# A change to a kernel

A Trainium2 kernel in raw Bass. Each change is traced through the code before it is run; then its result is given, and at the end why.

## The inputs

From the reference program:

~~~python
D_MODEL = 1024
BATCH = 1
SEQ = 256
DEPTH = 1
D_MIX = D_MODEL
D_CONV = D_MIX // 2
CONV_GROUPS = 8
D_GLA = D_MIX - D_CONV
GLA_HEADS = 4
HEAD_V = D_GLA // GLA_HEADS
HEAD_K = HEAD_V // 2
D_GLA_K = GLA_HEADS * HEAD_K
GATE_RANK = 16
GATE_NORMALIZER = 16.0
CHUNK = 64
D_FF = 2816
CONV_WIDTH = 3
EPS = 1e-6
SPLIT_SIZES = (D_CONV, D_CONV, D_CONV,
               D_GLA_K, D_GLA_K, D_GLA, D_GLA,
               GATE_RANK, GATE_RANK)
D_IN = sum(SPLIT_SIZES)
QBLK = 128
P_DIM = 256
MLA_HEADS = 8
Q_LORA = 256
KV_LORA = 128
NOPE_D = 64
ROPE_D = 32
V_D = 64
ROPE_THETA = 10000.0
ML_HEADS = 4
ML_HD = 128
ML_W = ML_HEADS * ML_HD
CONV_K = 4
MIX_W = MLA_HEADS * V_D + ML_W
IN_W = Q_LORA + KV_LORA + ROPE_D + ML_W + ML_W + ML_HEADS + ML_HEADS
N_GROUPS = 4
EXPERTS_PER_GROUP = 8
N_EXPERTS = N_GROUPS * EXPERTS_PER_GROUP
TOP_K = 2
D_EXPERT = 256
MOE_BLK = 128
_drawn_inputs = setup_inputs
def setup_inputs(seed=0):
    out = dict(first_inputs(seed))
    for name, value in second_inputs(seed + 1).items():
        if name != "x":
            out[name + "_2"] = value
    return out
def setup_inputs(seed=0):
    import zlib
    import numpy as np
    out = dict(_drawn_inputs(seed))
    spreads = {}
    factors = {'gate_bias_fwd': 2.871,
     'gate_bias_bwd': 2.804,
     'q_norm_g_2': 8.0,
     'kv_norm_g_2': 7.984,
     'conv_b_2': 3.882,
     'b_igate_2': 64.0,
     'mh_norm_g_2': 13.791,
     'ml_skip_2': 24.863,
     'b_router_group_2': 64.0,
     'b_router_expert_2': 42.057,
     'norm_ple_g_2': 64.0,
     'norm_ffn_g_2': 6.189}
    for name, (base, spread) in spreads.items():
        noise = np.random.default_rng([zlib.crc32(name.encode()), seed]).standard_normal(out[name].shape)
        drawn = base * np.exp(spread * noise) if base else spread * noise
        out[name] = jnp.asarray(drawn.astype(out[name].dtype))
    for name, factor in factors.items():
        out[name] = (out[name] * factor).astype(out[name].dtype)
    return out
~~~

## The kernel

This version passes the check below. Parts that the changes do not touch are left out, as marked.

~~~python
from contextlib import ExitStack
import numpy as np
import concourse.bass as bass
from concourse import mybir
F32 = mybir.dt.float32
F32R = mybir.dt.float32r
BF16 = mybir.dt.bfloat16
I32 = mybir.dt.int32
ALU = mybir.AluOpType
ACT = mybir.ActivationFunctionType
AX = mybir.AxisListType.X
P = 128
SEQ = 256
TB = SEQ // P
D = 1024
KD = D // P
# ... lines 17 to 19 left out
CH = 64
# ... lines 21 to 30 left out
A_SCALE = 1.0 / float(np.sqrt(NOPE + ROPE))
THETA = 10000.0
# ... lines 33 to 42 stand in the diff
def build(nc, a, out):
    with ExitStack() as ctx:
        sems = {}
        STEPS = {
            "pe_mix1": (("lr_done", 1), ("q_done", 1), ("pre_done", 2), ("k_done", 1), ("v_done", 2), ("gc_done", 2),
                        ("gv_done", 2), ("gb_done", 2), ("go_done", 2), ("scores_done", 4), ("kot_done", 2),
# ... lines 49 to 68 left out
        for group, steps in STEPS.items():
            base = 0
# ... lines 71 to 75 left out
        def sig(name):
            name = shared[name][0] if name in shared else name
            if name not in sems:
                sems[name] = ctx.enter_context(nc.semaphore(name))
            return sems[name]
        def sb(name, shape, dt=F32):
            return ctx.enter_context(nc.sbuf_tensor(name, shape, dt))
        ps = ctx.enter_context(nc.psum_tensor("ps", [P, 8, 512], F32))
        x_tok = sb("x_tok", [P, TB, D])
        hn = sb("hn", [P, TB, D])
        hT = sb("hT", [P, KD, SEQ])
        W_at = nc.sbuf_base
        W = sb("W", [P, SLOTS * UNIT])
        junk = sb("junk", [P, D])
        gbc = sb("gbc", [P, D])
        ident = sb("ident", [P, P])
        ones = sb("ones", [P, P])
# ... lines 93 to 95 left out
        prow = sb("prow", [P, P])
        par = sb("par", [P, P])
# ... lines 98 to 104 stand in the diff
            return [nc.alloc_sbuf_tensor_at(f"{name}_{part}", [P, n], F32R, offset=base + 4 * (word + k * n)).ap()
                    for k, part in enumerate(("high", "low"))]
        def slot(n):
            s = (n % SLOTS) * UNIT
            return W[:, s:s + UNIT]
# ... lines 110 to 114 left out
        off = [0]
        def take(n):
            o = off[0]
            off[0] += n
            assert off[0] <= NAR, off
            return arena[:, o:o + n]
        def v3(t, a_):
            return t.rearrange("p (a b) -> p a b", a=a_)
# ... lines 123 to 153 left out
        off[0] = 0
# ... lines 155 to 161 left out
        off[0] = 4224
# ... lines 163 to 167 left out
        brt = take(36)
        bif = take(2)
# ... lines 170 to 176 stand in the diff
        ptok = v3(take(512), 2)
        off[0] += -(arena_at // 4 + off[0]) % 8
        KEEP = off[0]
        w_up_hl = [v4(t, 4, KD) for t in split_pair("w_up", arena_at, KEEP, 4096)]
        uact_hl = [v4(t, 2, 2) for t in split_pair("uact", arena_at, KEEP + 8192, 1024)]
        hT_hl = [v3(t, KD) for t in split_pair("hT", W_at, 0, 2048)]
        w_dn_hl = [v3(t, 2) for t in split_pair("w_down", W_at, UNIT, 2048)]
# ... lines 184 to 201 left out
        off[0] = 0
# ... lines 203 to 215 left out
        mmv = v3(small[:, 18:34], 8)
        mstd = small[:, 34:42]
# ... lines 218 to 245 stand in the diff
        w_in = a["w_in"][0].rearrange("(k p) n -> p k n", p=P)
        w_out = a["w_out"][0].rearrange("(k p) n -> p k n", p=P)
# ... lines 248 to 254 left out
        w_pg = a["w_ple_gate_2"][0].rearrange("(k p) n -> p k n", p=P)
        wA = W[:, 5 * UNIT:6 * UNIT][:, 0:KD * 416].rearrange("p (k n) -> p k n", k=KD)
        PAN = [W[:, s * UNIT:(s + 1) * UNIT].rearrange("p (k n) -> p k n", k=KD) for s in range(SLOTS)]
# ... lines 258 to 270 stand in the diff
        DN = [W[:, 4 * UNIT + s * 2048:4 * UNIT + (s + 1) * 2048].rearrange("p (i n) -> p i n", i=2) for s in (0, 1)]
        KV_AT = (((3, 0), (1, 0), (3, 256)), ((0, 0), (4, 0), (0, 256)))
# ... lines 273 to 276 left out
        def _(sp):
# ... lines 278 to 280 left out
            for n, (src, width) in enumerate(dense):
                if n == 1:
                    sp.wait_ge(sig("frow_landed"), 16)
                if n >= SLOTS:
                    sp.wait_ge(sig("panel_used"), n - SLOTS + 1)
                sp.dma_start(panel(n, width), src).then_inc(sig(f"landed{n % SLOTS}"), 16)
# ... lines 287 to 290 left out
            def load_up(i, s):
                for g in range(2):
                    sp.dma_start(U[s][:, :, g, :],
                                 w_up[:, :, bass.ds(i * 256 + g * D_FF, 256)]).then_inc(sig(f"up_landed{s}"), 16)
            def load_down(i, s):
                sp.dma_start(DN[s], w_down[:, bass.ds(i * 2, 2), :]).then_inc(sig(f"down_landed{s}"), 16)
# ... lines 297 to 323 left out
            sp.dma_start(PAN[0], w_in2[:, :, C2_XM:C2_XM + 512]).then_inc(sig("xm_landed"), 16)
            sp.dma_start(PAN[1], w_in2[:, :, C2_Z:C2_Z + 512]).then_inc(sig("zw_landed"), 16)
# ... lines 326 to 328 left out
            sp.dma_start(wm[:, 1], a["w_mk_2"][0].rearrange("h d e -> d h e")).then_inc(sig("wm_landed"), 16)
            sp.dma_start(wm[:, 2], a["w_mv_2"][0].rearrange("h d e -> d h e")).then_inc(sig("wm_landed"), 16)
# ... lines 331 to 375 stand in the diff
            sp.wait_ge(sig("stored"), 32)
        @block.gpsimd
        def _(pool):
            pool.memset(ident[:], 0.0).then_inc(sig("cleared"), 1)
            pool.memset(ones[:], 1.0).then_inc(sig("cleared"), 1)
# ... lines 381 to 387 left out
            pool.affine_select(out=ident[:], in_=ident[:], compare_op=ALU.not_equal, fill=1.0, base=0,
                               pattern=[[-1, P]], channel_multiplier=1).then_inc(sig("ident_ready"), 1)
            pool.memset(rmask.rearrange("p (c t) -> p c t", t=CH)[:, :, 0:1], 0.0).then_inc(sig("rmask_ready"), 1)
            pool.affine_select(out=mask2[:, 0, :], in_=mask2[:, 0, :], compare_op=ALU.is_ge, fill=0.0, base=0,
                               pattern=[[1, P]], channel_multiplier=-1).then_inc(sig("mask_cut"), 1)
            pool.affine_select(out=mask2[:, 1, :], in_=mask2[:, 1, :], compare_op=ALU.is_ge, fill=0.0, base=0,
                               pattern=[[-1, P]], channel_multiplier=1).then_inc(sig("mask_cut"), 1)
            pool.wait_ge(sig("mask_cut"), 2)
            pool.affine_select(out=mask2[:, :, 0:CH], in_=mask2[:, :, 0:CH], compare_op=ALU.is_ge, fill=0.0,
                               base=CH - 1, pattern=[[0, 2], [0, CH]], channel_multiplier=-1).then_inc(sig("mask_cut"), 1)
            pool.affine_select(out=mask2[:, :, CH:P], in_=mask2[:, :, CH:P], compare_op=ALU.is_ge, fill=0.0,
                               base=-CH, pattern=[[0, 2], [0, CH]], channel_multiplier=1).then_inc(sig("mask_cut"), 1)
# ... lines 400 to 405 left out
            for i in range(ROPE // 2):
                inv = float(np.float32(1.0) / np.float32(np.float32(THETA) ** (np.float32(2 * i) / np.float32(ROPE))))
# ... lines 408 to 414 stand in the diff
                               pattern=[[-1, 4], [0, P]], channel_multiplier=1).then_inc(sig("const2"), 1)
            pool.wait_ge(sig("const2"), 1)
            pool.affine_select(out=cmask[:, 0:P], in_=cmask[:, 0:P], compare_op=ALU.is_ge, fill=NEG, base=0,
                               pattern=[[1, P]], channel_multiplier=-1).then_inc(sig("const2"), 1)
            pool.wait_ge(sig("const2"), 2)
            pool.affine_select(out=ustrict, in_=ustrict, compare_op=ALU.is_gt, fill=0.0, base=0,
                               pattern=[[1, P]], channel_multiplier=-1).then_inc(sig("const2"), 1)
# ... lines 422 to 444 left out
        def _(act):
            def link(ins, count=[0]):
                count[0] += 1
                ins.then_inc(sig("act_chain"), 1)
                act.wait_ge(sig("act_chain"), count[0])
            act.dma_start(prow[0:NROW, :], a["rows"]).then_inc(sig("rows_landed"), 16)
            act.dma_start(frow3, a["conv_ffn"][0].rearrange("t (r c) -> r t c", c=P)).then_inc(sig("frow_landed"), 16)
            act.dma_start(gbc[:], a["norm_mix_post"][0:1, :].broadcast_to([P, D])).then_inc(sig("gbc_landed"), 16)
# ... lines 453 to 474 left out
            act.copy(lr[0:RANK], ps[0:RANK, 2, :].rearrange("p (d t) -> p d t", d=2)).then_inc(sig("lr_ready"), 1)
# ... lines 476 to 570 left out
            for h in range(2):
                act.wait_ge(sig("xm_done"), at("xm_done", h + 1))
                act.copy(xmT[:, 2 * h:2 * h + 2, 3:259], v3(ps[:, 6 + h, :], 2)).then_inc(sig("xm_ready"), 1)
            for h in range(2):
                act.wait_ge(sig("z2_done"), at("z2_done", h + 1))
                act.activation(szT[:, 2 * h:2 * h + 2, :], v3(ps[:, 2 + h, :], 2), ACT.Silu).then_inc(sig("sz_ready"), 1)
            for h in range(M_HEADS):
                act.wait_ge(sig("conv2_done"), at("conv2_done", h + 1))
                act.activation(xcT[:, h, :], xcT[:, h, :], ACT.Silu, bias=par_c("conv_b_2", h)).then_inc(sig("xc_ready"), 1)
            for hp in range(4):
                act.wait_ge(sig("qa_done"), at("qa_done", hp + 1))
                act.copy(qTa[0:64, 2 * hp:2 * hp + 2, :], v3(ps[0:64, 2 * (hp % 2), :], 2)).then_inc(sig("qn_ready"), 1)
            for hp in range(4):
                act.wait_ge(sig("ka_done"), at("ka_done", hp + 1))
                act.copy(kTa[0:64, 2 * hp:2 * hp + 2, :], v3(ps[0:64, 4 + hp, :], 2)).then_inc(sig("kn_ready"), 1)
            for b in range(TB):
                act.wait_ge(sig("v2_done"), at("v2_done", b + 1))
                act.copy(v2[:, b, :], ps[:, b, :]).then_inc(sig("v2_ready"), 1)
            act.wait_ge(sig("ucol_ready"), at("ucol_ready", 1))
            act.activation(ufl, ufl, ACT.Exp, scale=-1.0).then_inc(sig("floor_ready"), 1)
            for h in range(2):
                act.wait_ge(sig("mq_done"), at("mq_done", h + 1))
                act.copy(mqT[:, 2 * h:2 * h + 2, :], v3(ps[:, 6 + h, :], 2)).then_inc(sig("mq_ready"), 1)
            for h in range(2):
                act.wait_ge(sig("mk_done"), at("mk_done", h + 1))
                act.mul(mkT[:, 2 * h:2 * h + 2, :], v3(ps[:, h, :], 2), float(P) ** -0.5).then_inc(sig("mk_ready"), 1)
            for b in range(TB):
                act.wait_ge(sig("mv_done"), at("mv_done", b + 1))
                act.copy(vext[:, b, :, 0:128], v3(ps[:, 3 - b, :], 4)).then_inc(sig("mv_ready"), 1)
# ... lines 600 to 602 left out
            for i in range(2 * 4 + 2):
# ... lines 604 to 611 left out
                if 1 <= i <= 8:
# ... lines 613 to 616 left out
                    act.copy(PTs[(i - 1) % 2][:, 0:n, :], v3(ps[:, 2 + (i - 1) % 2, 0:n * P], n)).then_inc(sig("PTs_ready"), 1)
                if i >= 2 and i % 2 == 1:
                    hp = (i - 2) // 2
                    act.wait_ge(sig("pv_done"), i - 1)
                    act.copy(hT[:, hp, :], ps[:, 4 + hp % 2, 0:256]).then_inc(sig("at_ready"), 1)
            for h in range(M_HEADS):
                act.activation(xcT[:, h, :], xcT[:, h, :], ACT.Copy, scale=par_c("ml_skip_2", h)).then_inc(sig("skip_ready"), 1)
# ... lines 624 to 626 left out
            act.wait_ge(sig("gsub_ready"), at("gsub_ready", 1))
            act.activation(g4[1], g4[1], ACT.Exp).then_inc(sig("rt_exp"), 1)
# ... lines 629 to 660 stand in the diff
                    act.wait_ge(sig("pg_done"), 2 * b + half + 1)
                    act.activation(sgate[:, b, 512 * half:512 * half + 512], ps[:, 4 + 2 * b + half, :],
# ... lines 663 to 665 left out
        def _(dve):
            def link(ins, count=[0]):
                count[0] += 1
                ins.then_inc(sig("dve_chain"), 1)
                dve.wait_ge(sig("dve_chain"), count[0])
# ... lines 671 to 690 left out
            def post_norm(r):
                dve.wait_ge(sig("gbc_landed"), 16 * (r + 1))
                for b in range(TB):
# ... lines 694 to 698 left out
                    dve.tensor_tensor(x_tok[:, b, :], x_tok[:, b, :], hn[:, b, :], ALU.add).then_inc(sig("x_ready"), 1)
            norm(0, "norm_mix_pre")
            for d, name in enumerate(("gate_bias_fwd", "gate_bias_bwd")):
                dve.wait_ge(sig("pre_done"), at("pre_done", d + 1))
                dve.tensor_tensor(v3(zz[:, d, :], 2), v3(ps[:, 4 + d, :], 2),
                                  par_c(name, 0, 2).unsqueeze(2).broadcast_to([P, 2, SEQ]), ALU.add).then_inc(sig("z_ready"), 1)
# ... lines 705 to 719 left out
            dve.sem_inc(sig("rest_ready"), 1)
# ... lines 721 to 732 left out
            for tap in range(3):
                for t in range(4):
                    w = par_c("conv_a", 4 * tap + t)
                    src = mT[:, t, tap:tap + 256]
                    if tap == 0:
                        ins = dve.tensor_scalar(cv[:, t, :], src, w, None, ALU.mult)
                    else:
                        ins = dve.scalar_tensor_tensor(cv[:, t, :], src, w, cv[:, t, :], ALU.mult, ALU.add)
# ... lines 741 to 758 left out
            for k in range(3):
                dve.wait_ge(sig("kv_done"), at("kv_done", 3))
                for d in range(2):
                    bank, o = KV_AT[d][k]
                    kv = v3(ps[:, bank, o:o + 256], 2)
                    if k == 0:
                        ins = dve.tensor_copy(S_st[:, 3 * d], kv)
# ... lines 766 to 909 left out
            for hp in range(4):
                dve.wait_ge(sig("qa_done"), at("qa_done", hp + 1))
                bank = 2 * (hp % 2)
# ... lines 913 to 941 left out
            for i in range(9):
# ... lines 943 to 951 left out
                if i < 8 and i % 2 == 1:
# ... lines 953 to 962 left out
                    dve.tensor_tensor(hmt.rearrange("p b (h e) -> p b h e", h=4)[:, :, h, :], nd[:, :, 0:128],
                                      den.unsqueeze(2).broadcast_to([P, 2, P]), ALU.mult).then_inc(sig("hm_ready"), 1)
# ... lines 965 to 969 left out
            dve.sem_inc(sig("mvar_ready"), 1)
# ... lines 971 to 985 left out
            for b in range(TB):
                dve.wait_ge(sig("y2_done"), at("y2_done", b + 1))
                dve.tensor_tensor(x_tok[:, b, :], x_tok[:, b, :],
                                  ps[:, 4 + 2 * b:6 + 2 * b, :].rearrange("p a b -> p (a b)"), ALU.add).then_inc(sig("x_ready"), 1)
            norm(3, "norm_ffn_g_2")
            dve.memset(RK, -1.0).then_inc(sig("rt_clear"), 1)
            dve.memset(WK, 0.0).then_inc(sig("rt_clear"), 1)
# ... lines 993 to 1018 left out
            first_max(em, sm[2], e32[2], io32, N_EXP)
            dve.tensor_tensor(sm[4], sm[2], sm[1], ALU.subtract).then_inc(sig("msub_ready"), 1)
            dve.wait_ge(sig("rt_exp"), 2)
            link(dve.tensor_reduce(sm[5], g4[1], AX, ALU.add))
            link(dve.scalar_tensor_tensor(sm[5], sm[4], 1.0, sm[5], ALU.add, ALU.mult))
            link(dve.reciprocal(sm[6], sm[5]))
            link(dve.tensor_tensor(sm[7], sm[6], sm[4], ALU.mult))
# ... lines 1026 to 1089 stand in the diff
                                  ps[:, 4 + 2 * b:6 + 2 * b, :].rearrange("p a b -> p (a b)"), ALU.add).then_inc(sig("x_ready"), 1)
            norm(4, "norm_ple_g_2")
            for b in range(TB):
                dve.wait_ge(sig("pw_done"), b + 1)
                for half in range(2):
                    dve.wait_ge(sig("sgate_ready"), 2 * b + half + 1)
# ... lines 1096 to 1105 left out
        def _(pe):
# ... lines 1107 to 1123 left out
            def landed(n):
                pe.wait_ge(sig(f"landed{n % SLOTS}"), 16 * (n // SLOTS + 1))
# ... lines 1126 to 1190 left out
            for k in range(3):
                for d in range(2):
                    c = (k, 3 - k)[d]
                    b, r = c // 2, 64 * (c % 2)
                    bank, o = KV_AT[d][k]
# ... lines 1196 to 1251 left out
            def up(p, q):
# ... lines 1253 to 1260 left out
            def down(p, q):
# ... lines 1262 to 1321 left out
            pe.sem_inc(sig("xm_used"), 1)
# ... lines 1323 to 1330 left out
            pe.sem_inc(sig("zw_used"), 1)
# ... lines 1332 to 1334 left out
            for hp in range(4):
                bank = 2 * (hp % 2)
# ... lines 1337 to 1364 left out
            pe.sem_inc(sig("uq_used"), 1)
# ... lines 1366 to 1395 left out
            pe.sem_inc(sig("wm_used"), 1)
# ... lines 1397 to 1463 left out
            for b in range(TB):
                for half in range(2):
                    pe.wait_ge(sig(f"wo{half}_landed"), 16)
# ... lines 1467 to 1471 left out
            pe.sem_inc(sig("wo_used"), 1)
# ... lines 1473 to 1483 left out
            pe.matmul(ps[:, 3, 0:32], ustrict, e32[3][:, 0, :], start=True, stop=True)
            pe.matmul(ps[:, 3, 32:64], ones[:], e32[3][:, 0, :], start=True, stop=False)
            pe.matmul(ps[:, 3, 32:64], ustrict, e32[3][:, 1, :], start=False, stop=True)
            pe.matmul(ps[:, 3, 64:96], ones[:], e32[3][:, 0, :], start=True, stop=False)
            pe.matmul(ps[:, 3, 64:96], ones[:], e32[3][:, 1, :], start=False, stop=True).then_inc(sig("rank_done"), 1)
            pe.wait_ge(sig("x_ready"), 6)
# ... lines 1490 to 1583 stand in the diff
                        last = pe.matmul(ps[:, 2 * b + half, :], pT[:, k, b * P:(b + 1) * P], wple[:, k, 512 * half:512 * half + 512],
                                         start=(k == 0), stop=(k == 1))
# ... lines 1586 to 1600 stand in the diff
    import concourse.bacc as _bacc
    from concourse import mybir as _mybir
    from concourse.bass_utils import run_bass_kernel_spmd as _run
    nc = _bacc.Bacc("TRN2", target_bir_lowering=False, num_devices=1)
# ... lines 1605 to 1610 stand in the diff
        args[name] = nc.dram_tensor(f"in_{name}_dram", a.shape, _mybir.dt.from_np(a.dtype), kind="ExternalInput").ap()
    out = nc.dram_tensor("out_0_dram", (1, SEQ, D), F32, kind="ExternalOutput").ap()
# ... lines 1613 to 1615 left out
~~~

## The check

Each version is built for the chip and then run in the instruction-level simulator with its race detector on. The run must end, and the outputs must be finite and agree with the reference within bounds. A version can fail by a data race, a semaphore race, a deadlock, NaN or inf, wrong values, a read of memory that it has not written, or a refusal by the build. The simulator fills memory that was never written with NaN and refuses most reads of bytes that still belong to an earlier tile.

## Change 1, to the kernel above

~~~diff
--- before.py
+++ after.py
@@ -33,10 +33,16 @@
 M_HEADS = 4
 C2_KR, C2_XM, C2_Z, C2_I = QL + KVL, QL + KVL + ROPE, QL + KVL + ROPE + 512, QL + KVL + ROPE + 1024
 N_EXP, N_GRP, EPG, F_EXP = 32, 4, 8, 256
-NEP = N_EXP // 2
-CAP = 64
+COLS = 4
+CAP = P // COLS
+NGRP8 = N_EXP // COLS
+MAXR = SEQ // CAP
+UPC, DNC = 4, 2
+CPG = UPC + DNC
+NCHUNK = NGRP8 * CPG
 UNIT = 4096
 SLOTS = 6
+RING = SLOTS + 1
 ROWS = (("norm_mix_pre", 8), ("norm_ffn_pre", 8), ("conv_a", 12), ("gate_bias_fwd", 2), ("gate_bias_bwd", 2),
         ("gla_head_norm", 1), ("norm_mix_g_2", 8), ("q_norm_g_2", 2), ("kv_norm_g_2", 1), ("conv_w_2", 16),
         ("conv_b_2", 4), ("mh_norm_g_2", 4), ("ml_skip_2", 4), ("norm_ffn_g_2", 8), ("norm_ple_g_2", 8))
@@ -98,7 +104,7 @@
         stat = sb("stat", [P, 64])
         small = sb("small", [P, 48])
         cw = sb("cw", [P, 132])[:]
-        NAR = 18688
+        NAR = 19072
         arena_at = nc.sbuf_base
         arena = sb("arena", [P, NAR])
         def split_pair(name, base, word, n):
@@ -170,7 +176,7 @@
         invrow = take(32)
         sgn = take(1)
         icol = take(1)
-        iot = take(64)
+        iot = take(SEQ)
         ustrict = take(P)
         onesr = take(256)
         posi = onesr
@@ -218,28 +224,36 @@
         ang, angr = hmt[:, 0, 0:256], hmt[:, 0, 256:512]
         rtb = [hmt[:, 1, 0:512], hmt[:, 0, 0:512]]
         off[0] = 0
-        OH = [v3(take(256), 2) for _ in range(2)]
-        OHW = [v3(take(256), 2) for _ in range(2)]
-        SC = [take(256) for _ in range(2)]
-        aT = [v3(take(256), 2) for _ in range(2)]
-        sg = [take(256) for _ in range(2)]
-        atok = [take(256) for _ in range(2)]
-        rkp = [take(4) for _ in range(2)]
-        wkp = [take(4) for _ in range(2)]
+        OH = v3(take(256), 2)
+        OHW = v3(take(256), 2)
+        SC = take(256)
+        aT = v3(take(256), 2)
+        sg = take(256)
+        atok = take(256)
         off[0] = KEEP
-        xg = [v3(take(1024), KD) for _ in range(2)]
-        Yp = [v3(take(1024), 2) for _ in range(2)]
-        RK = take(64)
-        WK = take(64)
+        xg = v3(take(1024), KD)
+        Yp = v3(take(1024), 2)
+        RK = v3(take(64), 2)
+        WK = v3(take(64), 2)
         Lg = v3(take(72), 2)
         e32 = [v3(take(64), 2) for _ in range(6)]
         g4 = [v3(take(8), 2) for _ in range(4)]
         sm = [take(2) for _ in range(12)]
-        nrf = take(8)
-        nri = nrf[:, 4:5].bitcast(I32)
+        rcnt = take(8)
+        rgt = take(56)
+        rtab = take(16)
+        rint = take(16).bitcast(I32)
         pT = v3(take(512), 2)
         sgate = v3(take(2048), 2)
-        assert off[0] <= NAR, off
+        XSLOT = NAR - UNIT
+        assert off[0] <= XSLOT, off
+        def ring(n):
+            m = n % RING
+            return W[:, m * UNIT:(m + 1) * UNIT] if m < SLOTS else arena[:, XSLOT:XSLOT + UNIT]
+        def up_chunk(n):
+            return ring(n).rearrange("p (c k n) -> p c k n", c=COLS, k=2)
+        def down_chunk(n):
+            return ring(n).rearrange("p (c n) -> p c n", c=COLS)
         def par_c(name, i, n=1):
             c = col[name] + i
             return par[:, c:c + n]
@@ -258,13 +272,9 @@
         uq = W[:, 2 * UNIT:2 * UNIT + 1536].rearrange("p (k n) -> p k n", k=2)
         ukv = W[:, 2 * UNIT + 1536:2 * UNIT + 2560]
         wm = W[:, 3 * UNIT:3 * UNIT + 1536].rearrange("p (m h e) -> p m h e", m=3, h=M_HEADS)
-        wple = W[:, 2 * UNIT:2 * UNIT + 2048].rearrange("p (k n) -> p k n", k=2)
-        GU = [[W[:, (3 * q + e) * UNIT:(3 * q + e + 1) * UNIT].rearrange("p (k g n) -> p k g n", k=KD, g=2)
-               for e in range(2)] for q in range(2)]
-        DE = [W[:, (3 * q + 2) * UNIT:(3 * q + 3) * UNIT].rearrange("p (e f n) -> p e f n", e=2, f=2) for q in range(2)]
-        w_ge = a["w_gate_e_2"][0].rearrange("e (k p) n -> p e k n", p=P)
-        w_ue = a["w_up_e_2"][0].rearrange("e (k p) n -> p e k n", p=P)
-        w_de = a["w_down_e_2"][0].rearrange("e (f p) n -> p e f n", p=P)
+        w_moe = a["w_moe"]
+        wple = ring(NCHUNK)[:, 0:2048].rearrange("p (k n) -> p k n", k=2)
+        wpg = [ring(NCHUNK + 1 + h).rearrange("p (k n) -> p k n", k=KD) for h in range(2)]
         def panel(n, width=512):
             return slot(n)[:, 0:KD * width].rearrange("p (k n) -> p k n", k=KD)
         U = [W[:, s * UNIT:(s + 1) * UNIT].rearrange("p (k g n) -> p k g n", k=KD, g=2) for s in (2, 3)]
@@ -331,45 +341,28 @@
             sp.dma_start(PAN[4], w_o[:, :, 0:512]).then_inc(sig("wo0_landed"), 16)
             sp.wait_ge(sig("a2_used"), 1)
             sp.dma_start(PAN[5], w_o[:, :, 512:1024]).then_inc(sig("wo1_landed"), 16)
-            def load_gu(expert, q, e):
-                for g, w in ((0, w_ge), (1, w_ue)):
-                    sp.dma_start(GU[q][e][:, :, g, :], w[:, bass.ds(expert, 1), :, :].rearrange("p e k n -> p (e k) n"))\
-                      .then_inc(sig(f"gu{e}_landed{q}"), 16)
-            def load_de(expert, q):
-                sp.dma_start(DE[q], w_de[:, bass.ds(expert, 2), :, :]).then_inc(sig(f"de_landed{q}"), 16)
-            sp.wait_ge(sig("xm_used"), 1)
-            load_gu(0, 0, 0)
-            sp.wait_ge(sig("zw_used"), 1)
-            load_gu(1, 0, 1)
-            sp.wait_ge(sig("uq_used"), 1)
-            load_de(0, 0)
-            sp.wait_ge(sig("wm_used"), 1)
-            load_gu(2, 1, 0)
-            sp.wait_ge(sig("wo_used"), 1)
-            load_gu(3, 1, 1)
-            load_de(2, 1)
+            def load_chunk(n):
+                g, j = divmod(n, CPG)
+                sp.dma_start(ring(n), w_moe[g, j]).then_inc(sig(f"ring{n % RING}_landed"), 16)
+            for n, name in enumerate(("xm_used", "zw_used", "uq_used", "wm_used", "wo_used", "wo_used", "wo_used")):
+                sp.wait_ge(sig(name), 1)
+                load_chunk(n)
             sp.wait_ge(sig("rounds_ready"), 1)
-            rounds = sp.value_load(nri[0:1, :], min_val=1, max_val=SEQ // CAP)
-            def reload_pair(h, t, q):
-                first, second, turn = t * 2, t * 2 + 1, h + 1
-                if not isinstance(t, int):
-                    first, second = sp.snap(first), sp.snap(second)
-                turn = sp.snap(turn)
-                for e in range(2):
-                    sp.wait_ge(sig(f"gu{e}_used{q}"), turn)
-                    load_gu((first, second)[e], q, e)
-                sp.wait_ge(sig(f"de_used{q}"), turn)
-                load_de(first, q)
-            with sp.Fori(0, rounds) as r:
-                with sp.Fori(0, NEP // 2 - 1) as i:
-                    for q in range(2):
-                        reload_pair(r * (NEP // 2) + i, i * 2 + 2 + q, q)
-                for q in range(2):
-                    reload_pair(r * (NEP // 2) + NEP // 2 - 1, q, q)
-            sp.wait_ge(sig("slots_free"), 1)
-            sp.dma_start(wple, a["w_ple_2"][0].rearrange("(k p) n -> p k n", p=P)).then_inc(sig("wple_landed"), 16)
-            sp.dma_start(PAN[3], w_pg[:, :, 0:512]).then_inc(sig("pg0_landed"), 16)
-            sp.dma_start(PAN[4], w_pg[:, :, 512:1024]).then_inc(sig("pg1_landed"), 16)
+            for n in range(RING, NCHUNK + 3):
+                g, j = divmod(n - RING, CPG)
+                if j == 0 or n == RING:
+                    ends = sp.value_load(rint[0:1, 8 + g:9 + g], min_val=1, max_val=NGRP8 * MAXR)
+                if j < UPC:
+                    sp.wait_ge(sig("upw_used"), ends * UPC + (j + 1))
+                else:
+                    sp.wait_ge(sig("downw_used"), ends * DNC + (j - UPC + 1))
+                if n < NCHUNK:
+                    load_chunk(n)
+                elif n == NCHUNK:
+                    sp.dma_start(wple, a["w_ple_2"][0].rearrange("(k p) n -> p k n", p=P)).then_inc(sig(f"ring{n % RING}_landed"), 16)
+                else:
+                    h = n - NCHUNK - 1
+                    sp.dma_start(wpg[h], w_pg[:, :, 512 * h:512 * h + 512]).then_inc(sig(f"ring{n % RING}_landed"), 16)
             for b in range(TB):
                 sp.wait_ge(sig("out_ready"), b + 1)
                 sp.dma_start(out[0, b * P:(b + 1) * P, :], hn[:, b, :]).then_inc(sig("stored"), 16)
@@ -408,7 +401,7 @@
                 pool.memset(invrow[0:1, i:ROPE:ROPE // 2], inv).then_inc(sig("cleared2"), 1)
                 n += 1
                 pool.wait_ge(sig("cleared2"), n)
-            pool.iota(iot, pattern=[[1, 64]], base=0, channel_multiplier=0,
+            pool.iota(iot, pattern=[[1, SEQ]], base=0, channel_multiplier=0,
                       allow_small_or_imprecise_dtypes=True).then_inc(sig("cleared2"), 1)
             pool.wait_ge(sig("cleared2"), n + 1)
             pool.affine_select(out=sel4[0:4], in_=sel4[0:4], compare_op=ALU.not_equal, fill=-1.0, base=0,
@@ -629,32 +622,25 @@
             act.wait_ge(sig("msub_ready"), at("msub_ready", 1))
             act.activation(sm[4], sm[4], ACT.Exp).then_inc(sig("rt_exp"), 1)
             act.wait_ge(sig("rounds_ready"), 1)
-            rounds = act.value_load(nri[0:1, :], min_val=1, max_val=SEQ // CAP)
-            for name in ("sc_ready", "sg_ready", "ypa_ready", "aT_ready"):
-                act.sem_inc(sig(name), 2)
-            def scatter_out(n, q):
-                act.wait_ge(sig("oht_done"), n + 3)
-                act.copy(SC[q], ps[:, 3, 0:256]).then_inc(sig("sc_ready"), 1)
-            def expert_act(n, q):
-                act.wait_ge(sig("u_done"), n + 3)
-                act.activation(sg[q], ps[:, 2, 0:F_EXP], ACT.Silu).then_inc(sig("sg_ready"), 1)
-            def rows_out(n, q):
-                act.wait_ge(sig("d_done"), n + 3)
-                act.copy(Yp[q][:, 0, :], ps[:, 3, :]).then_inc(sig("ypa_ready"), 1)
-            def act_step(n, q, more=True):
-                expert_act(n, q)
-                act.wait_ge(sig("at_done"), n + 3)
-                if more:
-                    scatter_out(n + 1, 1 - q)
-                act.copy(aT[q], v3(ps[:, 3, 256:512], 2)).then_inc(sig("aT_ready"), 1)
-                rows_out(n, q)
-            with act.Fori(0, rounds) as r:
-                scatter_out(r * NEP, 0)
-                act_step(r * NEP, 0)
-                with act.Fori(0, NEP // 2 - 1) as i:
-                    act_step(r * NEP + i * 2 + 1, 1)
-                    act_step(r * NEP + i * 2 + 2, 0)
-                act_step(r * NEP + NEP - 1, 1, more=False)
+            for name in ("sc_ready", "sg_ready", "ypa_ready", "ypb_ready", "aT_ready"):
+                act.sem_inc(sig(name), 1)
+            def act_step(n):
+                act.wait_ge(sig("upw_used"), n * UPC + 2 * UPC)
+                act.activation(sg, ps[:, 2, 0:F_EXP], ACT.Silu).then_inc(sig("sg_ready"), 1)
+                act.wait_ge(sig("oht_done"), n + 2)
+                act.copy(SC, ps[:, 3, 0:256]).then_inc(sig("sc_ready"), 1)
+                act.wait_ge(sig("at_done"), n + 2)
+                act.copy(aT, v3(ps[:, 3, 256:512], 2)).then_inc(sig("aT_ready"), 1)
+                act.wait_ge(sig("downw_used"), n * DNC + 2 * DNC)
+                act.copy(Yp[:, 1, :], ps[:, 2, :]).then_inc(sig("ypb_ready"), 1)
+                act.copy(Yp[:, 0, :], ps[:, 3, :]).then_inc(sig("ypa_ready"), 1)
+            begun = 0
+            for g in range(NGRP8):
+                rounds = act.value_load(rint[0:1, g:g + 1], min_val=1, max_val=MAXR)
+                with act.Fori(0, rounds) as r:
+                    act_step(begun + r)
+                if g + 1 < NGRP8:
+                    begun = act.value_load(rint[0:1, 8 + g:9 + g], min_val=1, max_val=NGRP8 * MAXR)
             norm(4)
             for b in range(TB):
                 for half in range(2):
@@ -1026,64 +1012,49 @@
             dve.tensor_tensor(e32[3], e32[1], e32[2], ALU.add).then_inc(sig("sel_ready"), 1)
             link(dve.tensor_tensor(e32[1], e32[1], wide(sm[6], N_EXP), ALU.mult))
             link(dve.tensor_tensor(e32[2], e32[2], wide(sm[7], N_EXP), ALU.mult))
-            link(dve.tensor_tensor(WK.rearrange("p (e b) -> p b e", b=2), e32[1], e32[2], ALU.add))
+            link(dve.tensor_tensor(WK, e32[1], e32[2], ALU.add))
             dve.wait_ge(sig("rank_done"), at("rank_done", 1))
             dve.wait_ge(sig("sel_ready"), at("sel_ready", 1))
             link(dve.scalar_tensor_tensor(e32[4], v3(ps[:, 3, 0:64], 2), 1.0, e32[3], ALU.add, ALU.mult))
-            link(dve.tensor_scalar(RK.rearrange("p (e b) -> p b e", b=2), e32[4], -1.0, None, ALU.add))
-            link(dve.tensor_reduce(nrf[:, 0:1], ps[:, 3, 64:96], AX, ALU.max))
-            for n in range(SEQ // CAP):
-                link(dve.tensor_scalar(nrf[:, 1 + (n > 0):2 + (n > 0)], nrf[:, 0:1], CAP * n + 0.5, None, ALU.is_gt))
-                if n:
-                    link(dve.tensor_tensor(nrf[:, 1:2], nrf[:, 1:2], nrf[:, 2:3], ALU.add))
-            dve.tensor_copy(nri, nrf[:, 1:2]).then_inc(sig("rounds_ready"), 1)
+            link(dve.tensor_scalar(RK, e32[4], -1.0, None, ALU.add))
+            link(dve.tensor_reduce(rcnt, ps[:, 3, 64:96].rearrange("p (g c) -> p g c", c=COLS), AX, ALU.max))
+            marks = iot.rearrange("p (m t) -> p m t", t=CAP)[:, 1:MAXR, 0]
+            link(dve.tensor_tensor(v3(rgt, 8), rcnt.unsqueeze(2).broadcast_to([P, NGRP8, MAXR - 1]),
+                                   marks.unsqueeze(1).broadcast_to([P, NGRP8, MAXR - 1]), ALU.is_gt))
+            link(dve.tensor_reduce(rtab[:, 0:8], v3(rgt, 8), AX, ALU.add))
+            link(dve.tensor_scalar(rtab[:, 0:8], rtab[:, 0:8], 1.0, None, ALU.add))
+            link(dve.tensor_tensor_scan(rtab[:, 8:16], ones[:, 0:8], rtab[:, 0:8], 0.0, ALU.mult, ALU.add))
+            dve.tensor_copy(rint, rtab).then_inc(sig("rounds_ready"), 1)
+            dve.memset(Yp, 0.0).then_inc(sig("step_clear"), 1)
+            dve.memset(SC, 0.0).then_inc(sig("step_clear"), 1)
             dve.wait_ge(sig("rounds_ready"), 1)
-            rounds = dve.value_load(nri[0:1, :], min_val=1, max_val=SEQ // CAP)
-            for name in ("oh_ready", "xg_ready", "a_ready", "ypb_ready"):
-                dve.sem_inc(sig(name), 2)
-            dve.sem_inc(sig("cols_ready"), 2)
-            def one_hot(n, t, q):
-                dve.wait_ge(sig("g_done"), n + 1)
-                dve.tensor_copy(rkp[q], RK[:, bass.ds(t * 4, 4)]).then_inc(sig("rk_ready"), 1)
-                dve.tensor_copy(wkp[q], WK[:, bass.ds(t * 4, 4)]).then_inc(sig("cols_ready"), 1)
-                dve.wait_ge(sig("rk_ready"), n + 1)
-                dve.wait_ge(sig("cols_ready"), n + 3)
-                for e in range(2):
-                    for b in range(TB):
-                        r_, w_ = (v[q][:, 2 * e + b:2 * e + b + 1] for v in (rkp, wkp))
-                        o = slice(CAP * e, CAP * e + CAP)
-                        dve.tensor_scalar(OH[q][:, b, o], iot, r_, None, ALU.is_equal).then_inc(sig("oh_part"), 1)
-                        ins = dve.tensor_scalar(OHW[q][:, b, o], iot, r_, w_, ALU.is_equal, ALU.mult)
-                        ins.then_inc(sig("oh_ready") if (e, b) == (1, 1) else sig("oh_part"), 1)
-            def gathered(n, q):
-                dve.wait_ge(sig("g_done"), n + 3)
-                for h in range(2):
-                    ins = dve.tensor_tensor(xg[q][:, 4 * h:4 * h + 4, :], v3(ps[:, h, :], 4),
-                                            par_c("norm_ffn_g_2", 4 * h, 4).unsqueeze(2).broadcast_to([P, 4, P]), ALU.mult)
-                    ins.then_inc(sig("xg_ready") if h else sig("xg_half"), 1)
-            def gate_up(n, q):
-                dve.wait_ge(sig("sg_ready"), n + 3)
-                dve.tensor_tensor(atok[q], sg[q], ps[:, 2, F_EXP:2 * F_EXP], ALU.mult).then_inc(sig("a_ready"), 1)
-            def rows_out(n, q):
-                dve.wait_ge(sig("d_done"), n + 3)
-                dve.tensor_copy(Yp[q][:, 1, :], ps[:, 2, :]).then_inc(sig("ypb_ready"), 1)
-            def dve_step(n, t, q, more=True):
-                if more:
-                    one_hot(n + 1, t + 1, 1 - q)
-                gate_up(n, q)
-                if more:
-                    gathered(n + 1, 1 - q)
-                rows_out(n, q)
-            with dve.Fori(0, rounds) as r:
-                one_hot(r * NEP, 0, 0)
-                gathered(r * NEP, 0)
-                dve_step(r * NEP, 0, 0)
-                with dve.Fori(0, NEP // 2 - 1) as i:
-                    dve_step(r * NEP + i * 2 + 1, i * 2 + 1, 1)
-                    dve_step(r * NEP + i * 2 + 2, i * 2 + 2, 0)
-                dve_step(r * NEP + NEP - 1, NEP - 1, 1, more=False)
-                dve.tensor_scalar(RK, RK, -float(CAP), None, ALU.add).then_inc(sig("rk_down"), 1)
-                dve.wait_ge(sig("rk_down"), r + 1)
+            for name in ("oh_ready", "ohw_ready", "xga_ready", "xgb_ready", "a_ready"):
+                dve.sem_inc(sig(name), 1)
+            def dve_step(n, g, r):
+                e0 = COLS * g
+                rank = RK[:, :, e0:e0 + COLS].unsqueeze(3).broadcast_to([P, 2, COLS, CAP])
+                wt = WK[:, :, e0:e0 + COLS].unsqueeze(3).broadcast_to([P, 2, COLS, CAP])
+                slots = iot[:, bass.ds(r * CAP, CAP)].unsqueeze(1).unsqueeze(1).broadcast_to([P, 2, COLS, CAP])
+                oh4, ohw4 = (t.rearrange("p b (c s) -> p b c s", c=COLS) for t in (OH, OHW))
+                dve.wait_ge(sig("gb_done"), n + 1)
+                dve.tensor_tensor(oh4, slots, rank, ALU.is_equal).then_inc(sig("oh_ready"), 1)
+                dve.wait_ge(sig("oh_ready"), n + 2)
+                dve.wait_ge(sig("oht_done"), n + 1)
+                dve.tensor_tensor(ohw4, oh4, wt, ALU.mult).then_inc(sig("ohw_ready"), 1)
+                for h, name in ((0, "a"), (1, "b")):
+                    dve.wait_ge(sig(f"g{name}_done"), n + 2)
+                    dve.tensor_tensor(xg[:, 4 * h:4 * h + 4, :], v3(ps[:, h, :], 4),
+                                      par_c("norm_ffn_g_2", 4 * h, 4).unsqueeze(2).broadcast_to([P, 4, P]),
+                                      ALU.mult).then_inc(sig(f"xg{name}_ready"), 1)
+                dve.wait_ge(sig("sg_ready"), n + 2)
+                dve.tensor_tensor(atok, sg, ps[:, 2, F_EXP:2 * F_EXP], ALU.mult).then_inc(sig("a_ready"), 1)
+            begun = 0
+            for g in range(NGRP8):
+                rounds = dve.value_load(rint[0:1, g:g + 1], min_val=1, max_val=MAXR)
+                with dve.Fori(0, rounds) as r:
+                    dve_step(begun + r, g, r)
+                if g + 1 < NGRP8:
+                    begun = dve.value_load(rint[0:1, 8 + g:9 + g], min_val=1, max_val=NGRP8 * MAXR)
             dve.wait_ge(sig("moe_done"), 1)
             for b in range(TB):
                 dve.tensor_tensor(x_tok[:, b, :], x_tok[:, b, :],
@@ -1490,94 +1461,80 @@
             for n in range(4):
                 pe.matmul(ps[:, 4 + n, :], zb[:, 0:P], zb[:], start=True, stop=False, skip_group_check=True)
             pe.wait_ge(sig("rounds_ready"), 1)
-            rounds = pe.value_load(nri[0:1, :], min_val=1, max_val=SEQ // CAP)
-            for name in ("oht_done", "g_done", "u_done", "at_done", "d_done", "scatter_done"):
-                pe.sem_inc(sig(name), 2)
-            def turn(n, q):
-                pe.wait_ge(sig("oh_ready"), n + 3)
+            pe.wait_ge(sig("step_clear"), 2)
+            for name, n in (("ga_done", 1), ("gb_done", 1), ("oht_done", 1), ("at_done", 1), ("upw_used", UPC), ("downw_used", DNC)):
+                pe.sem_inc(sig(name), n)
+            def landed_chunk(n):
+                pe.wait_ge(sig(f"ring{n % RING}_landed"), 16 * (n // RING + 1))
+            def gather(n):
+                pe.wait_ge(sig("oh_ready"), n + 2)
+                for h, name in ((0, "a"), (1, "b")):
+                    pe.wait_ge(sig(f"xg{name}_ready"), n + 1)
+                    for k in range(4 * h, 4 * h + 4):
+                        for b in range(TB):
+                            last = pe.matmul(ps[:, h, (k % 4) * P:(k % 4 + 1) * P], hn[:, b, k * P:(k + 1) * P], OH[:, b, :],
+                                             start=(b == 0), stop=(b == 1))
+                    last.then_inc(sig(f"g{name}_done"), 1)
+            def expert_up(n, g):
+                pe.wait_ge(sig("ypb_ready"), n + 1)
+                for j in range(UPC):
+                    landed_chunk(CPG * g + j)
+                    if j % 2 == 0:
+                        pe.wait_ge(sig("xga_ready" if j == 0 else "xgb_ready"), n + 2)
+                    for kk in range(2):
+                        k = 2 * j + kk
+                        for c in range(COLS):
+                            last = pe.matmul(ps[CAP * c:CAP * c + CAP, 2, :], xg[:, k, CAP * c:CAP * c + CAP],
+                                             up_chunk(CPG * g + j)[:, c, kk, :], start=(k == 0), stop=(k == KD - 1))
+                    last.then_inc(sig("upw_used"), 1)
+            def scatter(n):
                 pe.wait_ge(sig("ypa_ready"), n + 1)
-                for b in range(TB):
-                    last = pe.transpose(ps[:, 3, b * P:(b + 1) * P], OHW[q][:, b, :], ident[:])
-                last.then_inc(sig("oht_done"), 1)
-            def turn_act(n, q):
-                pe.wait_ge(sig("a_ready"), n + 3)
-                for f in range(2):
-                    last = pe.transpose(ps[:, 3, 256 + f * P:256 + (f + 1) * P], atok[q][:, f * P:(f + 1) * P], ident[:])
-                last.then_inc(sig("at_done"), 1)
-            def gather(n, q):
-                pe.wait_ge(sig("xg_ready"), n + 2)
-                for k in range(KD):
-                    for b in range(TB):
-                        last = pe.matmul(ps[:, k // 4, (k % 4) * P:(k % 4 + 1) * P], hn[:, b, k * P:(k + 1) * P], OH[q][:, b, :],
-                                         start=(b == 0), stop=(b == 1))
-                last.then_inc(sig("g_done"), 1)
-            def expert_up(n, h, q):
-                pe.wait_ge(sig("xg_ready"), n + 3)
-                pe.wait_ge(sig("ypb_ready"), n + 2)
-                for e in range(2):
-                    pe.wait_ge(sig(f"gu{e}_landed{q}"), h * 32 + 32)
-                for k in range(KD):
-                    for e in range(2):
-                        last = pe.matmul(ps[CAP * e:CAP * e + CAP, 2, :], xg[q][:, k, CAP * e:CAP * e + CAP],
-                                         GU[q][e][:, k, :, :], start=(k == 0), stop=(k == KD - 1))
-                last.then_inc(sig("u_done"), 1)
-                pe.wait_ge(sig("u_done"), n + 3)
-                pe.sem_inc(sig(f"gu0_used{q}"), 1)
-                pe.sem_inc(sig(f"gu1_used{q}"), 1)
-            def scatter(n, q):
-                pe.wait_ge(sig("ypa_ready"), n + 3)
-                pe.wait_ge(sig("ypb_ready"), n + 3)
+                pe.wait_ge(sig("ypb_ready"), n + 1)
+                pe.wait_ge(sig("sc_ready"), n + 1)
                 for b in range(TB):
                     for half in range(2):
-                        last = pe.matmul(ps[:, 4 + 2 * b + half, :], SC[q][:, b * P:(b + 1) * P], Yp[q][:, half, :],
+                        last = pe.matmul(ps[:, 4 + 2 * b + half, :], SC[:, b * P:(b + 1) * P], Yp[:, half, :],
                                          start=False, stop=True, skip_group_check=True)
                 last.then_inc(sig("scatter_done"), 1)
-            def expert_down(n, h, q):
-                pe.wait_ge(sig("aT_ready"), n + 3)
-                pe.wait_ge(sig(f"de_landed{q}"), h * 16 + 16)
-                for half, bank in ((0, 3), (1, 2)):
-                    for f in range(2):
-                        for e in range(2):
-                            last = pe.matmul(ps[CAP * e:CAP * e + CAP, bank, :], aT[q][:, f, CAP * e:CAP * e + CAP],
-                                             DE[q][:, e, f, 512 * half:512 * half + 512], start=(f == 0), stop=(f == 1))
-                last.then_inc(sig("d_done"), 1)
-                pe.wait_ge(sig("d_done"), n + 3)
-                pe.sem_inc(sig(f"de_used{q}"), 1)
-            def pe_step(n, h, q):
-                expert_up(n, h, q)
-                scatter(n - 1, 1 - q)
-                turn(n + 1, 1 - q)
-                turn_act(n, q)
-                gather(n + 1, 1 - q)
-                expert_down(n, h, q)
-            with pe.Fori(0, rounds) as r:
-                n0, h0 = r * NEP, r * (NEP // 2)
-                turn(n0, 0)
-                gather(n0, 0)
-                expert_up(n0, h0, 0)
-                pe.wait_ge(sig("sc_ready"), n0 + 3)
-                turn(n0 + 1, 1)
-                turn_act(n0, 0)
-                gather(n0 + 1, 1)
-                expert_down(n0, h0, 0)
-                with pe.Fori(0, NEP // 2 - 1) as i:
-                    pe_step(n0 + i * 2 + 1, h0 + i, 1)
-                    pe_step(n0 + i * 2 + 2, h0 + i + 1, 0)
-                expert_up(n0 + NEP - 1, h0 + NEP // 2 - 1, 1)
-                scatter(n0 + NEP - 2, 0)
-                turn_act(n0 + NEP - 1, 1)
-                expert_down(n0 + NEP - 1, h0 + NEP // 2 - 1, 1)
-                scatter(n0 + NEP - 1, 1)
-            pe.wait_ge(sig("scatter_done"), rounds * NEP + 2)
+            def turn(n):
+                pe.wait_ge(sig("ohw_ready"), n + 2)
+                for b in range(TB):
+                    last = pe.transpose(ps[:, 3, b * P:(b + 1) * P], OHW[:, b, :], ident[:])
+                last.then_inc(sig("oht_done"), 1)
+            def turn_act(n):
+                pe.wait_ge(sig("a_ready"), n + 2)
+                for f in range(2):
+                    last = pe.transpose(ps[:, 3, 256 + f * P:256 + (f + 1) * P], atok[:, f * P:(f + 1) * P], ident[:])
+                last.then_inc(sig("at_done"), 1)
+            def expert_down(n, g):
+                pe.wait_ge(sig("aT_ready"), n + 2)
+                for f in range(DNC):
+                    landed_chunk(CPG * g + UPC + f)
+                    for half, bank in ((1, 2), (0, 3)):
+                        for c in range(COLS):
+                            last = pe.matmul(ps[CAP * c:CAP * c + CAP, bank, :], aT[:, f, CAP * c:CAP * c + CAP],
+                                             down_chunk(CPG * g + UPC + f)[:, c, 512 * half:512 * half + 512],
+                                             start=(f == 0), stop=(f == 1))
+                    last.then_inc(sig("downw_used"), 1)
+            def pe_step(n, g):
+                gather(n)
+                expert_up(n, g)
+                scatter(n)
+                turn(n)
+                turn_act(n)
+                expert_down(n, g)
+            begun = 0
+            for g in range(NGRP8):
+                rounds = pe.value_load(rint[0:1, g:g + 1], min_val=1, max_val=MAXR)
+                with pe.Fori(0, rounds) as r:
+                    pe_step(begun + r, g)
+                begun = pe.value_load(rint[0:1, 8 + g:9 + g], min_val=1, max_val=NGRP8 * MAXR)
+            scatter(begun)
+            pe.wait_ge(sig("scatter_done"), begun + 1)
             pe.sem_inc(sig("moe_done"), 1)
-            for q in range(2):
-                for e in range(2):
-                    pe.wait_ge(sig(f"gu{e}_landed{q}"), rounds * (NEP * 16) + 32)
-                pe.wait_ge(sig(f"de_landed{q}"), rounds * (NEP * 8) + 16)
-            pe.sem_inc(sig("slots_free"), 1)
             norm(4)
             pe.wait_ge(sig("pT_ready"), at("pT_ready", 1))
-            pe.wait_ge(sig("wple_landed"), 16)
+            landed_chunk(NCHUNK)
             for b in range(TB):
                 for half in range(2):
                     for k in range(2):
@@ -1586,15 +1543,15 @@
                 last.then_inc(sig("pw_done"), 1)
             for b in range(TB):
                 for half in range(2):
-                    pe.wait_ge(sig(f"pg{half}_landed"), 16)
+                    landed_chunk(NCHUNK + 1 + half)
                     for k in range(KD):
-                        last = pe.matmul(ps[:, 4 + 2 * b + half, :], hT[:, k, b * P:(b + 1) * P], PAN[3 + half][:, k, :],
+                        last = pe.matmul(ps[:, 4 + 2 * b + half, :], hT[:, k, b * P:(b + 1) * P], wpg[half][:, k, :],
                                          start=(k == 0), stop=(k == KD - 1))
                     last.then_inc(sig("pg_done"), 1)
 _INS = ["x", "norm_mix_post", "norm_ffn_post", "w_in", "gate_up_fwd", "gate_up_bwd", "w_out", "w_up",
         "conv_ffn", "w_down", "p_2", "positions_2", "w_in_2", "w_uq_2", "w_ukv_2", "w_mq_2", "w_mk_2", "w_mv_2",
         "b_igate_2", "b_fgate_2", "w_o_2", "w_router_group_2", "b_router_group_2", "w_router_expert_2",
-        "b_router_expert_2", "w_gate_e_2", "w_up_e_2", "w_down_e_2", "w_ple_2", "w_ple_gate_2",
+        "b_router_expert_2", "w_ple_2", "w_ple_gate_2",
         "final_norm_g_2"]
 def kernel(**inputs):
     import numpy as _np
@@ -1605,6 +1562,10 @@
     arrays, args = {}, {}
     laid_out = {name: inputs[name] for name in _INS}
     laid_out["rows"] = _np.concatenate([_np.asarray(inputs[name]).reshape(-1, P) for name, _ in ROWS])
+    up = _np.concatenate([_np.asarray(inputs[name])[0] for name in ("w_gate_e_2", "w_up_e_2")], axis=2)
+    up = up.reshape(NGRP8, COLS, UPC, 2, P, 2 * F_EXP).transpose(0, 2, 4, 1, 3, 5).reshape(NGRP8, UPC, P, UNIT)
+    down = _np.asarray(inputs["w_down_e_2"])[0].reshape(NGRP8, COLS, DNC, P, D).transpose(0, 2, 3, 1, 4).reshape(NGRP8, DNC, P, UNIT)
+    laid_out["w_moe"] = _np.concatenate([up, down], axis=1)
     for name, value in laid_out.items():
         a = _np.ascontiguousarray(value)
         arrays[f"in_{name}_dram"] = a
~~~

### Trace

1. Hunks in order.
 - Constants: COLS 4, CAP 32, NGRP8 8, MAXR 8, UPC 4, DNC 2, CPG 6, NCHUNK 48, RING 7.
 - NAR goes from 18688 to 19072. `iot` grows from 64 to 256 words.
 - OH, OHW, SC, aT, sg, atok, xg and Yp become single buffers. RK and WK become [P,2,32]. New: rcnt, rgt, rtab, rint. A seventh ring slot sits at arena word 14976.
 - SP: `load_chunk` fills the ring and waits on `upw_used`/`downw_used`. The last three ring entries are wple and two wpg halves.
 - Pool: `iota` over 256.
 - ACT: new `act_step` over banks 2 and 3. DVE: round table, memsets, `dve_step`. PE: new step functions over banks 0 to 7. Host: `w_moe`.

2. Space. The printed tensors, in bytes per partition: arena 76288, W 98304, x_tok/hn/hT 24576, junk and gbc 8192, ident/ones 1024, prow/par 1024, stat, small and cw 976. The sum is 210384 against about 212992 usable. Lines 93 to 95 are not shown, so the total cannot be closed. The growth is 1536 bytes. Above KEEP the MoE takes are 1024+1024+64+64+72+384+32+24+8+56+16+16+512+2048 = 5344 words. `w_up_hl` and `uact_hl` need KEEP+10240 ≤ 19072, so KEEP ≤ 8832 and KEEP+5344 ≤ 14176, below XSLOT 14976.

3. Round table. `marks` takes iot columns 32, 64 … 224, seven values. A count of 32 gives 1 round, 33 gives 2, 256 gives 1+7 = 8. Shapes are [P,8,7] on both inputs, reduced to [P,8]. The scan multiplies the state by 1 and adds, so rtab[8+g] is the running total, at most 64. `rint` is signalled by `rounds_ready`, and every `value_load` follows a wait on it.

4. One-hot operands. `slots`, `rank` and the output are [P,2,4,32], three free dims, within the three 3-D patterns of the two-tensor form. RK is no longer lowered per round; `iot[:, bass.ds(r * CAP, CAP)]` moves instead, ending at 7·32+32 = 256. An unselected token has RK = -1 and matches nothing.

5. Ring on SP. Chunk n replaces chunk n-7. For n = 7 (g 0, j 0, ends E) the wait is 4E+1. `upw_used` starts at 4, and the last step E-1 raises it to 4+4(E-1)+1 = 4E+1 after chunk 0. Down: 2E+f+1 equals 2+2(E-1)+f+1. Middle n = 30: divmod(23,6) = (3,5), down wait 2E+2. Last n = 50: (7,1), up wait 4E+2. PE waits 16·7 on ring 6 for n = 48, and seven loads (6, 13 … 48) supply it; for n = 49, 16·8 on ring 0. Each slot has one DMA in flight, so its counter is unambiguous.

6. Does chunk 6 at word 14976 overwrite live arena data? It waits for `wo_used`. The second block's takes at lines 184 to 201 and the body before `pe.sem_inc(sig("wo_used"), 1)` are left out, so this cannot be settled from the printed lines.

7. First scatter. `scatter(0)` reads SC and Yp; `pe.wait_ge(sig("step_clear"), 2)` puts both memsets before it. Later it needs ypa, ypb and sc at n+1, which start at 1 and gain 1 per step. `scatter_done` ends at begun+1, as awaited.

8. Reuse of single buffers.
 - OH: DVE waits `gb_done` n+1, so gather n-1 is done. OHW: `oht_done` n+1.
 - xg: DVE's previous atok followed `sg_ready`, which followed all of `upw_used` for step n-1.
 - SC: ACT waits `oht_done` n+2; turn(n) follows scatter(n) on PE, and matmuls complete in program order.
 - Yp: ACT waits `downw_used` 2n+4, after that scatter. aT: the same wait one step earlier.
 - atok and sg: ACT's earlier `at_done` wait orders both.

9. Quadrants. `ps[CAP * c:CAP * c + CAP, 2, :]` puts four experts at partitions 0, 32, 64, 96. start=True clears bits only in the quadrant written, so four interleaved groups in one bank are independent. In gather, each 128-column pair closes before the next start.

10. Banks 0 to 2. gather writes bank 0 after `xga_ready` n+1 and bank 1 after `xgb_ready` n+1, so DVE reads one bank while PE fills the other. Bank 2: expert_up waits `ypb_ready` n+1; ACT reads it after `upw_used` 4n+8; DVE reads it after `sg_ready`; expert_down reaches it through `a_ready`, `at_done` and `aT_ready`. All ordered.

11. Bank 3. PE runs `turn(n)`, writing columns 0:256 and incrementing `oht_done`, then `turn_act(n)`, writing columns 256:512 after `pe.wait_ge(sig("a_ready"), n + 2)`. ACT runs `act.wait_ge(sig("oht_done"), n + 2)` then `act.copy(SC, ps[:, 3, 0:256])`. What orders that copy against turn_act's transposes?
 - At n = 0: `a_ready` 2 comes from DVE after `sg_ready` 2, which ACT raises before the SC copy. Nothing in that chain includes the SC copy.
 - PE's only wait on `sc_ready` is in scatter at n+1, the previous copy. ACT waits for `at_done` only after the SC copy.
 - So turn_act(0) and the SC copy are both released after turn(0), with no edge between them. The same holds at a middle step and the last one.

12. Could timing keep them apart? `a_ready` needs one ACT op and one DVE op after expert_up, while PE first runs four 512-column scatter matmuls and turn. `a_ready` will normally be set already, so the transposes start right after turn, just when ACT is released. Overlap is likely, and no semaphore excludes it.

13. Is different columns enough? The Trainium skill's PSUM page states that a TensorE write and a ScalarE read of one bank and quadrant at once collide even at disjoint columns; the hardware does not arbitrate. Both accesses span all 128 partitions of bank 3. The removed code had the guard: `act.wait_ge(sig("at_done"), n + 3)` stood before `scatter_out(n + 1, 1 - q)`, and the first step held PE with `pe.wait_ge(sig("sc_ready"), n0 + 3)`. Neither survives.

14. Remaining places. expert_down's start in bank 3 waits `aT_ready` n+2, behind SC on ACT's FIFO queue. wple products in banks 0 to 3 follow the final scatter's ypa and ypb waits. Host layout: up becomes (g, j, p, c, kk, n), down (g, f, p, c, n), matching `up_chunk` and `down_chunk`.

15. Weighing. The counts, ring and buffer reuse close. The unordered pair in bank 3 arises at the first step and every later one. The unseen arena overlay and SBUF total are weaker doubts. The forecast is a PSUM bank conflict between ACT's SC copy and PE's turn_act, reported as a data race.

Verdict before the run: it fails with a data race (chance of passing: 24 in 100).

### Result

The version failed with a data race.

~~~text
PsumBankConflict: PSUM bank conflict (core 0): DVE READ(ps) and the earlier PE WRITE(ps) both use PSUM bank 1, partitions 0-31, and nothing orders them: the earlier instruction is PE instruction #2062 and engine DVE is only synchronized with PE instructions through #2054.
Prior Instruction I-4116 :  PE Matmult out=[dt.float32@ps_set+896:[[4096, 128], [1, 128]]] in=[dt.float32@arena_set+128:[[19072, 128], [1, 128]], dt.float32@hn_set+1920:[[2048, 128], [1, 128]]] start_tensor_calc=False stop_tensor_calc=True tile_size=(128, 128) tile_position=(0, 0)  update:S[pe_mix1]++1
Current Instruction I-2309 : DVE TensorTensor wait:S[pe_mix1]>=R[DVE_tmp_2301] out=[dt.float32@arena_set+7340:[[19072, 128], [1, 512]]] in=[dt.float32@ps_set+512:[[4096, 128], [1, 512]], dt.float32@par_set+76:[[128, 128], [1, 4], [0, 128]]] op=AluOpType.mult  update:S[xgb_ready]++1
~~~

## Trying a fix

DVE's read of bank 1 (ps_set+512, `update:S[xgb_ready]++1`) is unordered after PE's matmul at ps_set+896, the last of gather's second half. Both PE's update and DVE's wait name `pe_mix1`, not `gb_done`. `STEPS` already lists `("gb_done", 2)` in group `pe_mix1`, and `sig` maps a shared name onto its group. The change's new MoE counter `gb_done` lands there, where the mixer has already counted far past n + 2, so `dve.wait_ge(sig(f"g{name}_done"), n + 2)` passes at once; #2054 is eight matmuls earlier, the end of bank 0's half. The wait that frees OH is equally void. A repair needs an unshared counter. The same missing order holds in bank 3, where step 11 found the SC copy against `turn_act`; waiting for `sc_ready` n + 2 closes it.

~~~diff
--- before.py
+++ after.py
@@ -1037,5 +1037,5 @@
                 slots = iot[:, bass.ds(r * CAP, CAP)].unsqueeze(1).unsqueeze(1).broadcast_to([P, 2, COLS, CAP])
                 oh4, ohw4 = (t.rearrange("p b (c s) -> p b c s", c=COLS) for t in (OH, OHW))
-                dve.wait_ge(sig("gb_done"), n + 1)
+                dve.wait_ge(sig("gather_b_done"), n + 1)
                 dve.tensor_tensor(oh4, slots, rank, ALU.is_equal).then_inc(sig("oh_ready"), 1)
                 dve.wait_ge(sig("oh_ready"), n + 2)
@@ -1043,5 +1043,5 @@
                 dve.tensor_tensor(ohw4, oh4, wt, ALU.mult).then_inc(sig("ohw_ready"), 1)
                 for h, name in ((0, "a"), (1, "b")):
-                    dve.wait_ge(sig(f"g{name}_done"), n + 2)
+                    dve.wait_ge(sig(f"gather_{name}_done"), n + 2)
                     dve.tensor_tensor(xg[:, 4 * h:4 * h + 4, :], v3(ps[:, h, :], 4),
                                       par_c("norm_ffn_g_2", 4 * h, 4).unsqueeze(2).broadcast_to([P, 4, P]),
@@ -1463,5 +1463,5 @@
             pe.wait_ge(sig("rounds_ready"), 1)
             pe.wait_ge(sig("step_clear"), 2)
-            for name, n in (("ga_done", 1), ("gb_done", 1), ("oht_done", 1), ("at_done", 1), ("upw_used", UPC), ("downw_used", DNC)):
+            for name, n in (("gather_a_done", 1), ("gather_b_done", 1), ("oht_done", 1), ("at_done", 1), ("upw_used", UPC), ("downw_used", DNC)):
                 pe.sem_inc(sig(name), n)
             def landed_chunk(n):
@@ -1475,5 +1475,5 @@
                             last = pe.matmul(ps[:, h, (k % 4) * P:(k % 4 + 1) * P], hn[:, b, k * P:(k + 1) * P], OH[:, b, :],
                                              start=(b == 0), stop=(b == 1))
-                    last.then_inc(sig(f"g{name}_done"), 1)
+                    last.then_inc(sig(f"gather_{name}_done"), 1)
             def expert_up(n, g):
                 pe.wait_ge(sig("ypb_ready"), n + 1)
@@ -1504,4 +1504,5 @@
             def turn_act(n):
                 pe.wait_ge(sig("a_ready"), n + 2)
+                pe.wait_ge(sig("sc_ready"), n + 2)
                 for f in range(2):
                     last = pe.transpose(ps[:, 3, 256 + f * P:256 + (f + 1) * P], atok[:, f * P:(f + 1) * P], ident[:])
~~~

Both gather halves now count on their own semaphores from 1, so n + 2 means this step's half is complete and n + 1 the previous step's. The added `sc_ready` wait cannot deadlock: ahead of the copy ACT waits for `upw_used` 4n+8 and `oht_done` n + 2, which `expert_up(n)` and `turn(n)` raise before `turn_act(n)`. One more semaphore is allocated, but the change removed several. The remaining risks are the unseen arena overlays under chunk 6 and other hidden names; they weigh less than the closed counts. Chance of passing: 84 in 100.

The patched version passed the check.

The run confirms that the patched version passes; it was not run on a chip. Unshared counters cure the reported fault. The try says that a repair needs one; a wait on the shared counter that adds the mixer's total to n + 2 would order the pair too. The added `sc_ready` wait was never run alone, so its need rests on the code: step 11's pair has no other edge. It gives up the overlap of ACT's SC copy with PE's `turn_act` transposes, an order that bank 3 needs. The design of the change stays whole.

## Why change 1 failed

The rule comes from `sig` and `STEPS`: a listed name has no counter of its own. Before the change, `gathered` waited on `g_done`, which is not among the printed names of `STEPS`. That version passed with small counts, so `g_done` was presumably counted apart; the rest of the table is left out.

A chip would be harmed: the Trainium skill's PSUM page says a TensorE write and a VectorE read of one bank and quadrant are not arbitrated, raise `PSUM_COLLISION`, and mostly return wrong data. Partial sums could also be read early.

The trace in hindsight. Reached by a wrong cause: step 11's pair is not the one reported, and no step checked `gb_done` against `STEPS`.

Step 10, "DVE reads one bank while PE fills the other … All ordered": false; the bank 1 wait is on `pe_mix1`, already at least 21 against 2.

Step 8, "DVE waits `gb_done` n+1, so gather n-1 is done": that wait proves nothing. `sg_ready` before the previous `atok` supplies the order.

Step 15 forecasts ACT's SC copy against `turn_act`; the message names DVE against `gather`. Its "The counts, ring and buffer reuse close" is false for the count of `gb_done`, which does not start from zero.

Step 11's bank 3 pair is unordered in the code, but no run reported it.

Step 12's timing is a guess. Steps 2 and 6 rested on left-out lines.

To carry over. When a change adds a semaphore name to a kernel that maps names through a table such as `STEPS`, look the name up there: a wait that counts from small values on an already advanced shared counter passes at once.
